# Streaming order and destinations of the second token block's input-projection chunks in the hybrid trunk

A Trainium2 kernel in raw Bass, reviewed for correctness before it was run.

## The reference

~~~python
import math
import jax, jax.numpy as jnp
from jax import lax
import numpy as np
D_MODEL = 1024
BATCH = 1
SEQ = 256
DEPTH = 2
CHUNK = 64
N_META = 16
BLOCK_Q = 128
MIX_WIDTH = D_MODEL
A_HEADS = 8
A_HEAD_DIM = (MIX_WIDTH // 2) // A_HEADS
A_WIDTH = A_HEADS * A_HEAD_DIM
B_GROUPS = 8
B_WIDTH = MIX_WIDTH // 2
B_CONV = 3
AB_IN = 3 * A_WIDTH + 3 * B_WIDTH
CF_INNER = D_MODEL
CF_CONV = 31
PEER_HEADS = 8
PEER_KEY_DIM = 256
PEER_HALF = PEER_KEY_DIM // 2
N_KEYS = 128
N_EXPERTS = N_KEYS * N_KEYS
PEER_TOPK = 16
PEER_BLOCK = 128
N_EVEN = (DEPTH + 1) // 2
N_ODD = DEPTH // 2
EPS = 1e-6
kernel_name = "hybrid_stickbreak_shortconv_conformer_peer"
def rmsnorm(x, g):
    xf = x.astype(jnp.float32)
    y = xf * lax.rsqrt(jnp.mean(xf * xf, axis=-1, keepdims=True) + EPS) * g.astype(jnp.float32)
    return y.astype(x.dtype)
def layernorm(x, g, b):
    xf = x.astype(jnp.float32)
    mu = jnp.mean(xf, axis=-1, keepdims=True)
    var = jnp.mean(jnp.square(xf - mu), axis=-1, keepdims=True)
    y = (xf - mu) * lax.rsqrt(var + EPS) * g.astype(jnp.float32) + b.astype(jnp.float32)
    return y.astype(x.dtype)
def causal_depthwise_conv(x, w):
    K, C = w.shape
    return lax.conv_general_dilated(
        x, w[:, None, :].astype(x.dtype), window_strides=(1,), padding=[(K - 1, 0)],
        dimension_numbers=('NWC', 'WIO', 'NWC'), feature_group_count=C)
def stick_breaking_attention(q, k, v):
    B, H, L, dh = q.shape
    nb = L // BLOCK_Q
    qb = q.reshape(B, H, nb, BLOCK_Q, dh).transpose(2, 0, 1, 3, 4)
    key_pos = jnp.arange(L)
    scale = 1.0 / math.sqrt(dh)
    def block(args):
        q_blk, start = args
        z = jnp.einsum('bhqd,bhkd->bhqk', q_blk, k).astype(jnp.float32) * scale
        q_pos = start + jnp.arange(BLOCK_Q)
        mask = key_pos[None, :] < q_pos[:, None]
        log_beta = jax.nn.log_sigmoid(z)
        log_not = jnp.where(mask, jax.nn.log_sigmoid(-z), 0.0)
        log_w = log_beta + lax.cumsum(log_not, axis=3, reverse=True) - log_not
        w = jnp.where(mask, jnp.exp(log_w), 0.0)
        return jnp.einsum('bhqk,bhkd->bhqd', w.astype(v.dtype), v)
    out = lax.map(block, (qb, jnp.arange(nb, dtype=jnp.int32) * BLOCK_Q))
    return out.transpose(1, 2, 0, 3, 4).reshape(B, H, L, dh)
def mixer_ab(y, w_in, conv_w, w_out):
    B, L, _ = y.shape
    proj = y @ w_in
    q, k, v, gate_b, gate_c, h = jnp.split(proj, 6, axis=-1)
    to_heads = lambda t: t.reshape(B, L, A_HEADS, A_HEAD_DIM).transpose(0, 2, 1, 3)
    a_out = stick_breaking_attention(to_heads(q), to_heads(k), to_heads(v))
    a_out = a_out.transpose(0, 2, 1, 3).reshape(B, L, A_WIDTH)
    b_out = gate_b * causal_depthwise_conv(gate_c * h, conv_w)
    return jnp.concatenate([a_out, b_out], axis=-1) @ w_out
def mixer_conformer(y, w_pw1, b_pw1, conv_w, conv_b, ln_g, ln_b, w_pw2, b_pw2):
    z = y @ w_pw1 + b_pw1
    a, g = jnp.split(z, 2, axis=-1)
    z = a * jax.nn.sigmoid(g)
    z = causal_depthwise_conv(z, conv_w) + conv_b
    z = jax.nn.silu(layernorm(z, ln_g, ln_b))
    return z @ w_pw2 + b_pw2
def peer(y, w_q, sub_keys, u, v):
    B, L, D = y.shape
    T = B * L
    yt = y.reshape(T, D)
    q = (yt @ w_q).reshape(T, PEER_HEADS, 2, PEER_HALF)
    s = jnp.einsum('thpc,pnc->thpn', q, sub_keys).astype(jnp.float32)
    val, idx = lax.top_k(s, PEER_TOPK)
    cand = val[:, :, 0, :, None] + val[:, :, 1, None, :]
    cand_idx = idx[:, :, 0, :, None] * N_KEYS + idx[:, :, 1, None, :]
    top_val, top_pos = lax.top_k(cand.reshape(T, PEER_HEADS, PEER_TOPK * PEER_TOPK), PEER_TOPK)
    expert = jnp.take_along_axis(cand_idx.reshape(T, PEER_HEADS, -1), top_pos, axis=-1)
    gate = jax.nn.softmax(top_val, axis=-1).astype(y.dtype)
    nb = T // PEER_BLOCK
    def block(args):
        xb, eb, gb = args
        ub = jnp.take(u, eb, axis=0)
        act = gb * jax.nn.gelu(jnp.einsum('thkd,td->thk', ub, xb), approximate=False)
        vb = jnp.take(v, eb, axis=0)
        return jnp.einsum('thk,thkd->td', act, vb)
    out = lax.map(block, (yt.reshape(nb, PEER_BLOCK, D),
                          expert.reshape(nb, PEER_BLOCK, PEER_HEADS, PEER_TOPK),
                          gate.reshape(nb, PEER_BLOCK, PEER_HEADS, PEER_TOPK)))
    return out.reshape(B, L, D)
def setup_inputs(seed: int = 0) -> dict:
    key = jax.random.key(seed)
    ks = jax.random.split(key, 20)
    n = lambda k, shape, s: jax.random.normal(k, shape, jnp.float32) * s
    D = D_MODEL
    return {
        "x": n(ks[0], (BATCH, SEQ, D), 1.0),
        "meta_tokens": n(ks[1], (N_META, D), 1.0),
        "mix_norm_g": 1.0 + n(ks[2], (DEPTH, D), 0.02),
        "ffn_norm_g": 1.0 + n(ks[3], (DEPTH, D), 0.02),
        "final_norm_g": 1.0 + n(ks[4], (D,), 0.02),
        "ab_w_in": n(ks[5], (N_EVEN, D, AB_IN), D ** -0.5),
        "ab_conv_w": n(ks[6], (N_EVEN, B_CONV, B_WIDTH), B_CONV ** -0.5),
        "ab_w_out": n(ks[7], (N_EVEN, MIX_WIDTH, D), MIX_WIDTH ** -0.5),
        "cf_w_pw1": n(ks[8], (N_ODD, D, 2 * CF_INNER), D ** -0.5),
        "cf_b_pw1": n(ks[9], (N_ODD, 2 * CF_INNER), 0.02),
        "cf_conv_w": n(ks[10], (N_ODD, CF_CONV, CF_INNER), CF_CONV ** -0.5),
        "cf_conv_b": n(ks[11], (N_ODD, CF_INNER), 0.02),
        "cf_ln_g": 1.0 + n(ks[12], (N_ODD, CF_INNER), 0.02),
        "cf_ln_b": n(ks[13], (N_ODD, CF_INNER), 0.02),
        "cf_w_pw2": n(ks[14], (N_ODD, CF_INNER, D), CF_INNER ** -0.5),
        "cf_b_pw2": n(ks[15], (N_ODD, D), 0.02),
        "peer_w_q": n(ks[16], (DEPTH, D, PEER_HEADS * PEER_KEY_DIM), D ** -0.5),
        "peer_sub_keys": n(ks[17], (DEPTH, 2, N_KEYS, PEER_HALF), PEER_HALF ** -0.5),
        "peer_u": n(ks[18], (DEPTH, N_EXPERTS, D), D ** -0.5),
        "peer_v": n(ks[19], (DEPTH, N_EXPERTS, D), PEER_HEADS ** -0.5),
    }
def reference(x, meta_tokens, mix_norm_g, ffn_norm_g, final_norm_g, ab_w_in, ab_conv_w,
              ab_w_out, cf_w_pw1, cf_b_pw1, cf_conv_w, cf_conv_b, cf_ln_g, cf_ln_b,
              cf_w_pw2, cf_b_pw2, peer_w_q, peer_sub_keys, peer_u, peer_v):
    B, S, D = x.shape
    L = S + N_META
    Lp = -(-L // BLOCK_Q) * BLOCK_Q
    h = jnp.concatenate([
        jnp.broadcast_to(meta_tokens.astype(x.dtype)[None], (B, N_META, D)),
        x,
        jnp.zeros((B, Lp - L, D), x.dtype)], axis=1)
    for i in range(DEPTH):
        y = rmsnorm(h, mix_norm_g[i])
        if i % 2 == 0:
            j = i // 2
            h = h + mixer_ab(y, ab_w_in[j], ab_conv_w[j], ab_w_out[j])
        else:
            j = i // 2
            h = h + mixer_conformer(y, cf_w_pw1[j], cf_b_pw1[j], cf_conv_w[j], cf_conv_b[j],
                                    cf_ln_g[j], cf_ln_b[j], cf_w_pw2[j], cf_b_pw2[j])
        y = rmsnorm(h, ffn_norm_g[i])
        h = h + peer(y, peer_w_q[i], peer_sub_keys[i], peer_u[i], peer_v[i])
    h = rmsnorm(h, final_norm_g)
    return h[:, N_META:N_META + S, :]
_drawn_inputs = setup_inputs
def setup_inputs(seed=0):
    import zlib
    import numpy as np
    out = dict(_drawn_inputs(seed))
    spreads = {}
    factors = {'final_norm_g': 2.882,
     'cf_b_pw1': 3.456,
     'cf_ln_g': 3.454,
     'cf_ln_b': 3.677,
     'cf_b_pw2': 2.72}
    for name, (base, spread) in spreads.items():
        noise = np.random.default_rng([zlib.crc32(name.encode()), seed]).standard_normal(out[name].shape)
        drawn = base * np.exp(spread * noise) if base else spread * noise
        out[name] = __import__('jax').numpy.asarray(drawn.astype(out[name].dtype))
    for name, factor in factors.items():
        out[name] = (out[name] * factor).astype(out[name].dtype)
    return out
~~~

## The kernel before

This version read memory that it had not written, or went out of bounds:

~~~text
RuntimeError: Attempt to read data for sbuf tensor side (id: 45) accessed memory that's uninitialized
~~~

Parts that the change does not touch are left out, as marked.

~~~python
import concourse.bass as bass
from concourse import mybir
from contextlib import ExitStack
P = 128
D = 1024
C = D // P
META, SEQ = 16, 256
L = META + SEQ
AH, AW = 8, D // 2
DH, AC = AW // AH, AW // P
KC, CK = 3, 31
H, NK, NE = 8, 128, 16384
TOPK = 16
GT = P // H
NG = L // GT
EPS = 1e-6
LOW = -3.0e38
NB = 4
R = 12
NDIAG = 20
IN_ORDER = [0, 4, 1, 5, 2, 6, 3, 7, 8, 9, 10, 11, 16, 20, 17, 21, 18, 22, 19, 23, 12, 13, 14, 15]
TA = P
PAR = {}
NPAR = 0
for _name, _n in (("mix_g", 2 * C), ("ffn_g", 2 * C), ("fin_g", C), ("ab_w", KC * AC), ("pw1_b", 2 * C), ("cv_b", C),
                  ("ln_g", C), ("ln_b", C), ("pw2_b", C), ("conv", C * CK), ("keys", 4 * NK)):
    PAR[_name] = NPAR
    NPAR += _n
def hybrid_trunk(nc, xT, smalls, wall, uv, out):
    f32, u32 = mybir.dt.float32, mybir.dt.uint32
    ALU, ACT = mybir.AluOpType, mybir.ActivationFunctionType
    AX = mybir.AxisListType.X
    TB = L - TA
    T2 = L - 2 * P
    ZW = 2 * TB + T2
    HH = AH // 2
    G0, G1 = NG, SEQ // GT
    N = G0 + G1
    GF = TA // GT
    GA = 9
    BLOCKS = [(0, GA * GT, META), (GA * GT, L - GA * GT, GA * GT)]
    STEP0 = [GA, G0]
    NSIDE = 7
    DVECONV, PECONV = (0, 1, 2), (3, 4, 5, 6, 7)
    TAPS = [(c, k) for c in PECONV for k in range(CK)]
    def place(n):
        return n if n < G0 else n - G0 + 1
    def layer_of(n):
        return int(n >= G0)
    def window(n, q):
        for w in range(2):
            if 0 <= 4 * (n - STEP0[w]) + q < 4 * NSIDE:
                return w, 4 * (n - STEP0[w]) + q
        return 0, -1
    FRONT = {-3: [("inB", k) for k in range(4)], -2: [("inB", k) for k in range(4, 8)], -1: [("inB", k) for k in range(8, 12)],
             0: [("inB", 12), ("inB", 13)], 1: [("inB", 14), ("inB", 15)],
             2: [("inB", 16), ("inB", 17), ("vt", 0), ("vt", 1)],
             3: [("inB", 18), ("inB", 19), ("z", 0), ("z", 1)], 4: [("inB", 20), ("inB", 21)],
             5: [("z", 2), ("z", 3), ("suf", 0), ("suf", 1)], 6: [("inB", 22), ("inB", 23)],
             7: [("av", 0), ("z", 4), ("z", 5), ("suf", 2), ("suf", 3)],
             9: [("av", 1), ("z", 6), ("z", 7), ("suf", 4), ("suf", 5)],
             11: [("av", 2), ("suf", 6), ("suf", 7)], 13: [("av", 3)], 19: [("ssB", 0)]}
    for k in range(8):
        FRONT.setdefault(14 + k // 2, []).append(("outB", k))
    for k in range(16):
        FRONT.setdefault(21 + k // 3, []).append(("qB", k))
    JOB = {}
    for name, count in (("inA", 24), ("outA", 8), ("qA", 16)):
        for k in range(count):
            JOB[name, k] = len(JOB)
    for u in sorted(FRONT):
        for job in FRONT[u]:
            JOB[job] = len(JOB)
    for w in range(2):
        for name, count in (("ss%d", 1), ("pw1%d", 16), ("conv%d", len(PECONV)), ("mean%d", 1), ("var%d", 1), ("pw2%d", 8),
                            ("ns%d", 1), ("q1%d", 16)):
            for k in range(count):
                JOB[name % w, k] = len(JOB)
    STREAM = [(k, JOB["inA", k]) for k in range(24)] + [(24 + k, JOB["outA", k]) for k in range(8)]
    WQ0 = 32
    LOADED = {job: i for i, (_, job) in enumerate(STREAM)}
    IN_B = list(range(12, 24)) + list(range(8, 12)) + list(range(8))
    for name, rows_, count in (("inB", IN_B, 24), ("outB", range(24, 32), 8), ("qB", range(32, 48), 16)):
        for k in range(count):
            LOADED[JOB[name, k]] = len(STREAM)
            STREAM.append((rows_[k], JOB[name, k]))
    for w in range(2):
        for name, row, count in (("pw1%d", 48, 16), ("pw2%d", 64, 8), ("q1%d", 72, 16)):
            for k in range(count):
                LOADED[JOB[name % w, k]] = len(STREAM)
                STREAM.append((row + k, JOB[name % w, k]))
    ctx = ExitStack()
    with ctx:
        def sb(name, shape, dt=f32):
            return ctx.enter_context(nc.sbuf_tensor(name, shape, dt))
        def sem(name):
            return ctx.enter_context(nc.semaphore(name))
        ring = sb("ring", [P, R, 2 * D])
        flat = ring[:, :, :].rearrange("p a b -> p (a b)")
        def carver(flat):
            room = [0]
            def carve(*shape):
                n = 1
                for s in shape:
                    n *= s
                a = flat[:, room[0]:room[0] + n]
                room[0] += n
                assert room[0] <= flat.shape[1]
                if len(shape) == 1:
                    return a
                return a.rearrange("p (a b) -> p a b", b=shape[1])
            return carve, room
        wring = sb("wring", [P, NB, C, P])
        hT = sb("hT", [P, C, L])
        yT = sb("yT", [P, C, L])
        qT = sb("qT", [P, 2, NG, H, GT])
        params = sb("params", [P, NPAR])
        ident = sb("ident", [P, P])
        ones = sb("ones", [P, P])
        tri = sb("tri", [P, P])
        above = sb("above", [P, P])
        bar = sb("bar", [P, P])
        sel = sb("sel", [P, GT])
        sel4 = sb("sel4", [P, GT])
        iota16 = sb("iota16", [P, TOPK])
        epsc = sb("epsc", [P, 1])
        rstd = sb("rstd", [P, L])
        yg = sb("yg", [P, C, H, GT])
        val = sb("val", [P, 2, TOPK])
        idx = sb("idx", [P, 2, TOPK], u32)
        idxf = sb("idxf", [P, 2, TOPK])
        rest = sb("rest", [P, 2, NK])
        cand = sb("cand", [P, TOPK, TOPK])
        cand2 = sb("cand2", [P, TOPK, TOPK])
        topv = sb("topv", [P, TOPK])
        topp = sb("topp", [P, TOPK], u32)
        posu = sb("posu", [P, 2, TOPK], u32)
        posf = sb("posf", [P, 2, TOPK])
        hot = sb("hot", [P, 2, TOPK, TOPK])
        picked = sb("picked", [P, 2, TOPK])
        expert = sb("expert", [P, 2, TOPK], u32)
        negm = sb("negm", [P, 1])
        gexp = sb("gexp", [P, 2, TOPK])
        gsum = sb("gsum", [P, 2])
        grec = sb("grec", [P, 1])
        dots = sb("dots", [P, TOPK])
        gel = sb("gel", [P, TOPK])
        coef = sb("coef", [P, TOPK])
        mix = sb("mix", [P, TOPK, 2 * GT])
        osb = sb("osb", [P, D])
        BW = BLOCKS[0][1]
        side_ = sb("side", [P, 8448])
        xs = sb("xs", [P, BW])
        rs = sb("rs", [P, BW])
        fsq = sb("fsq", [P, C, GT])
        fsum = sb("fsum", [P, GT])
        frs = sb("frs", [P, GT])
        fo = sb("fo", [P, 2, C, GT])
        carve, room = carver(side_)
        sqb = carve(C, BW)
        diag = carve(NDIAG, P)
        gz = carve(C, L + CK - 1)
        ga = carve(4, BW)
        sg = carve(4, BW)
        cv = carve(C, P)
        mu = carve(P)
        carve, room = carver(side_)
        vtok = carve(3, AW)
        kT = carve(AC, L)
        mixT = carve(C, TB)
        qB = carve(AC, TB)
        free = room[0]
        sqB0 = carve(C, TB)
        room[0] = free
        gate = carve(12, TB)
        cxB = carve(AC, TB + KC - 1)
        ctB = carve(AC, TB)
        vB = carve(AC, TB)
        room[0] = free
        ZB = carve(4, ZW)
        AB = carve(4, ZW)
        SB = carve(4, ZW)
        room[0] = free
        sqB = carve(C, TB)
        carve, room = carver(flat[:, 0:8 * D])
        sq = carve(C, TA)
        hg2 = carve(C, TA)
        Z = carve(AH, TA)
        A = carve(AH, TA)
        S = carve(AH, TA)
        qA = carve(AC, TA)
        vA = carve(AC, TA)
        gc = carve(AC, TA)
        cx = carve(AC, TA + KC - 1)
        ct = carve(AC, TA)
        wq0 = flat[:, 8 * D:24 * D].rearrange("p (k c n) -> p k c n", c=C, n=P)
        ps = ctx.enter_context(nc.psum_tensor("ps", [P, 8, 512], f32))
        yrep = ps[:, 2:4, :].rearrange("p a b -> p (a b)")
        psc = ps[:, 4, 0:2 * NK]
        po = ps[:, 5:7, :]
        pt = ps[:, 7, 0:C * GT].rearrange("p (c t) -> p c t", t=GT)
        pf = ps[:, 7, C * GT:C * GT + GT]
        def par(name, i):
            return params[:, PAR[name] + i:PAR[name] + i + 1]
        keysT = params[:, PAR["keys"]:PAR["keys"] + 4 * NK].rearrange("p (s k) -> p s k", k=NK)
        convT = params[:, PAR["conv"]:PAR["conv"] + C * CK].rearrange("p (c k) -> p c k", k=CK)
        def tokens(n):
            return slice(place(n) * GT, place(n) * GT + GT)
        s_x = [sem("s_x0"), sem("s_x1"), sem("s_x2")]
        s_par = sem("s_par")
        s_w = [sem(f"s_w{b}") for b in range(NB)]
        s_wq = [sem(f"s_wq{i}") for i in range(8)]
        s_const = sem("s_const")
        s_pad = sem("s_pad")
        s_sel = sem("s_sel")
        s_mask = sem("s_mask")
        s_sqx = sem("s_sqx")
        s_ssx = sem("s_ssx")
        s_rmx = sem("s_rmx")
        s_yx = sem("s_yx")
        s_zp = sem("s_zp")
        s_zeB = sem("s_zeB")
        s_lnB = sem("s_lnB")
        s_sB = sem("s_sB")
        s_lw2 = sem("s_lw2")
        s_lwB = sem("s_lwB")
        s_ewB = sem("s_ewB")
        s_bB = sem("s_bB")
        s_resB = sem("s_resB")
        s_sqB = sem("s_sqB")
        s_rmB = sem("s_rmB")
        s_fsum = sem("s_fsum")
        s_hg = sem("s_hg")
        s_sq = sem("s_sq")
        s_ss = sem("s_ss")
        s_rms = sem("s_rms")
        s_chain = sem("s_chain")
        s_proj = sem("s_proj")
        s_bank = [sem("s_bank0"), sem("s_bank1")]
        s_vt = sem("s_vt")
        s_vte = sem("s_vte")
        s_z = sem("s_z")
        s_ze = sem("s_ze")
        s_act = sem("s_act")
        s_ln = sem("s_ln")
        s_sp = sem("s_sp")
        s_suf = sem("s_suf")
        s_lw = sem("s_lw")
        s_ew = sem("s_ew")
        s_av = sem("s_av")
        s_ave = sem("s_ave")
        s_b = sem("s_b")
        s_res = sem("s_res")
        s_sq2 = sem("s_sq2")
        s_hg2 = sem("s_hg2")
        s_y = sem("s_y")
        s_yg = sem("s_yg")
        s_yr = sem("s_yr")
        s_sc = sem("s_sc")
        s_psc = sem("s_psc")
        s_top = sem("s_top")
        s_exp = sem("s_exp")
        s_idx = sem("s_idx")
        s_g = [sem(f"s_g{i}") for i in range(R)]
        s_dot = sem("s_dot")
        s_gel = sem("s_gel")
        s_m = sem("s_m")
        s_vm = sem("s_vm")
        s_oe = sem("s_oe")
        s_ot = sem("s_ot")
        s_ha = sem("s_ha")
        s_ga = sem("s_ga")
        s_gz = sem("s_gz")
        s_dg = sem("s_dg")
        s_dgu = sem("s_dgu")
        s_cv = sem("s_cv")
        s_mu = sem("s_mu")
        s_xc = sem("s_xc")
        s_bsq = sem("s_bsq")
        s_rt = sem("s_rt")
        s_xn = sem("s_xn")
        s_sz = sem("s_sz")
# ... lines 283 to 288 left out
        Y_MIX = [3, 5]
        Y_FFN = [4, 6]
# ... lines 291 to 338 left out
        def _(act):
# ... lines 340 to 387 left out
            def gates_(k):
# ... lines 389 to 393 left out
                elif k < 16:
                    dst = vB[:, k - 12, :]
                elif IN_B[k] < AC:
                    dst = qB[:, IN_B[k], :]
                else:
                    dst = kT[:, IN_B[k] - AC, TA:L]
                act.copy(dst, src).then_inc(s_bank[m % 2], 1)
            def scores_out(h):
# ... lines 402 to 830 left out
        def _(dve):
# ... lines 832 to 867 left out
            for k in range(24):
                m, row = JOB["inA", k], IN_ORDER[k]
                src = ps[:, m % 2, 0:TA]
                dve.wait_ge(s_proj, m + 1)
# ... lines 872 to 1205 left out
def kernel(**inputs):
# ... lines 1207 to 1224 left out
    pairs = [k for c in range(C) for k in (c, C + c)]
    wall = _np.concatenate([chunks(a["ab_w_in"][0], IN_ORDER), chunks(a["ab_w_out"][0], range(8)),
                            chunks(a["peer_w_q"][0], range(16)), chunks(a["cf_w_pw1"][0], pairs),
                            chunks(a["cf_w_pw2"][0], range(8)), chunks(a["peer_w_q"][1], range(16))], axis=0)
# ... lines 1229 to 1231 left out
    for name, v in (("xT", xT), ("smalls", smalls), ("wall", wall), ("uv", uv)):
        v = _np.ascontiguousarray(v)
        arrays[f"in_{name}_dram"] = v
        args.append(nc.dram_tensor(f"in_{name}_dram", v.shape, _mybir.dt.from_np(v.dtype), kind="ExternalInput").ap())
    args.append(nc.dram_tensor("out_0_dram", (SEQ // GT, P, C * GT), _mybir.dt.float32, kind="ExternalOutput").ap())
# ... lines 1237 to 1241 left out
~~~

## The change

The first layer's input projection runs in two token blocks: tokens 0–127 up front, and the remaining 144 tokens interleaved with later work through the `FRONT` schedule. The change makes the second block produce its q and k chunks in alternating order, as the first block does. Each pair of heads then has both of its operands in `qB` and `kT` before its scores are computed, so `("z", 0)` no longer reads a part of `side` that has not been written.

~~~diff
--- before.py
+++ after.py
@@ -78,9 +78,9 @@
                 JOB[name % w, k] = len(JOB)
     STREAM = [(k, JOB["inA", k]) for k in range(24)] + [(24 + k, JOB["outA", k]) for k in range(8)]
     WQ0 = 32
     LOADED = {job: i for i, (_, job) in enumerate(STREAM)}
-    IN_B = list(range(12, 24)) + list(range(8, 12)) + list(range(8))
+    IN_B = list(range(12, 24)) + list(range(8, 12)) + IN_ORDER[:8]
     for name, rows_, count in (("inB", IN_B, 24), ("outB", range(24, 32), 8), ("qB", range(32, 48), 16)):
         for k in range(count):
             LOADED[JOB[name, k]] = len(STREAM)
             STREAM.append((rows_[k], JOB[name, k]))
~~~

## The check

The check is the build for the chip, then a run in the instruction-level simulator with its race detector on. The run must end, and the outputs must be finite and agree with the reference within bounds. The ways it can end:

A. it passes
B. a data race: two accesses to the same memory (SBUF, PSUM or DRAM) that nothing orders, a PSUM bank conflict among them
C. a semaphore race: a wait that different increments can meet, or an increment or clear that is not ordered with a wait and can change what the wait sees
D. deadlock or hang: instructions wait on each other for ever, whether the build finds the cycle, the simulator stops, or the run times out
E. NaN or inf turns up in an output or on the way
F. wrong values: finite, but they differ from the reference by more than the check allows
G. a read of memory that was never written or still holds another tile's data, or an access out of bounds
H. the build refuses the kernel: no space, an operand or instruction that the hardware rules do not allow, or a check of the builder such as low-precision accumulation
I. the chip stops the program with an error

## The review, before the run

`IN_B` has two visible uses. It gives the weight row that is streamed for each `inB` job (`STREAM.append((rows_[k], JOB[name, k]))`), and it gives the slot that ScalarE copies the result into (`qB[:, IN_B[k], :]` or `kT[:, IN_B[k] - AC, TA:L]`). Both uses need tracing.

**The earlier uninitialised read.** `FRONT` puts `inB` 16–17 at step 2, `inB` 18–19 with `z` 0–1 at step 3, and `inB` 20–21 at step 4.
- With `range(8)`, jobs 16–19 filled `qB` slots 0–3. `kT[:, 0, TA:L]` came only from job 20, after `z` 0 in program order, so the error fits.
- Now jobs 16..23 fill qB0, kT0, qB1, kT1, qB2, kT2, qB3, kT3.
- Each head is 64 wide, so heads 0–1 need chunk 0, from jobs 16–17. Heads 2–3 at step 5 need jobs 18–19, and heads 4–5 at step 7 need jobs 20–21. Heads 6–7 at step 9 need jobs 22–23.
- The projection alternates two banks (`m % 2`). If reuse waits on `s_bank`, issuing job 19 implies that job 17 was evacuated, so `z` 0 is covered. The last pair is covered in the same way, because `av` 0 and `z` 4 at step 7 reuse the banks of jobs 22 and 23.

**Counts and order.** `IN_B` is still a permutation of 0..23. `JOB` numbers, `LOADED` positions, the length of `STREAM`, ring slots and increments per bank are all unchanged. `act.copy(dst, src).then_inc(s_bank[m % 2], 1)` still fires once per job. No new hang or semaphore race comes from the edit.

**Space and shapes.** `AC` is 4, so `qB` indices run 0..3 and `kT` indices 0..3, all in bounds. `kT` is 4×272 wide and `TA:L` is 144 columns, matching `TB`. `qB` and `kT` lie below `free` in the carve, so `ZB`, `AB` and `SB` do not overwrite them. A 144-column fp32 result fits one PSUM bank.

**Which weights a row holds.** This is the least trusted place. The host builds the first 24 rows of `wall` with `chunks(a["ab_w_in"][0], IN_ORDER)`, so wall row r holds column chunk `IN_ORDER[r]`. Block A confirms this: it streams row k, and DVE takes `row = IN_ORDER[k]` as the chunk identity.

Block B streams row `IN_B[k]` but stores by `IN_B[k]` as if that were the chunk number. The chunk really computed is `IN_ORDER[IN_B[k]]`:
- k=16: row 0, chunk 0 (q0) → qB0, correct.
- k=17: row 4, chunk 2 (q2) → kT0, should be k0.
- k=18: row 1, chunk 4 (k0) → qB1, should be q1.
- k=19: row 5, chunk 6 (k2) → kT1, should be k1.
- k=20: row 2, chunk 1 (q1) → qB2, should be q2.
- k=21: row 6, chunk 3 (q3) → kT2, should be k2.
- k=22: row 3, chunk 5 (k1) → qB3, should be q3.
- k=23: row 7, chunk 7 (k3) → kT3, correct.

Applying `IN_ORDER[:8]` to rows that are already interleaved permutes them a second time. Rows `range(8)` already gave the alternating data; the destination should have used `IN_ORDER[IN_B[k]]`. The v rows 8–11 are fixed points of `IN_ORDER` and are correct. The gate rows 12–23 keep their earlier order.

**Effect.** Every head pair of block B has a wrong q or a wrong k for tokens 128–271. The projected chunks have similar magnitudes, so the scores stay ordinary and finite and no NaN is expected. The stick-breaking weights no longer match the reference ones. The error enters the residual stream, then PEER's top-k choice, for output rows 112–255 of 256. That is far beyond rounding.

**Remaining doubt.** The rest of the block B path may not have run to the end before, so a second uninitialised read (the 16-key tile of `ZB`/`SB`) or a race on the overlaid `side` buffers could come first. No shown line points to one.

Chances: A 5%, B 6%, C 2%, D 3%, E 2%, F 73%, G 8%, H 1%, I 0%.

Forecast: F

## The result

The version gave wrong values.

~~~text
output 0 (1, 256, 1024): relative error 5.817e-01 (under 2e-2 is asked for); farthest at (0, 245, 232): -6.298187732696533 for 4.587326526641846
~~~

## The repair

A later version passed the same check. Against the failing version:

~~~diff
--- before.py
+++ after.py
@@ -74,19 +74,19 @@
     for w in range(2):
         for name, count in (("ss%d", 1), ("pw1%d", 16), ("conv%d", len(PECONV)), ("mean%d", 1), ("var%d", 1), ("pw2%d", 8),
                             ("ns%d", 1), ("q1%d", 16)):
             for k in range(count):
                 JOB[name % w, k] = len(JOB)
     STREAM = [(k, JOB["inA", k]) for k in range(24)] + [(24 + k, JOB["outA", k]) for k in range(8)]
     WQ0 = 32
     LOADED = {job: i for i, (_, job) in enumerate(STREAM)}
     IN_B = list(range(12, 24)) + list(range(8, 12)) + IN_ORDER[:8]
-    for name, rows_, count in (("inB", IN_B, 24), ("outB", range(24, 32), 8), ("qB", range(32, 48), 16)):
+    for name, rows_, count in (("inB", [IN_ORDER.index(c) for c in IN_B], 24), ("outB", range(24, 32), 8), ("qB", range(32, 48), 16)):
         for k in range(count):
             LOADED[JOB[name, k]] = len(STREAM)
             STREAM.append((rows_[k], JOB[name, k]))
     for w in range(2):
         for name, row, count in (("pw1%d", 48, 16), ("pw2%d", 64, 8), ("q1%d", 72, 16)):
             for k in range(count):
                 LOADED[JOB[name % w, k]] = len(STREAM)
                 STREAM.append((row + k, JOB[name % w, k]))
     ctx = ExitStack()
~~~

## Why

**Two numberings.** Row r of `wall` in its first 24 rows holds column chunk `IN_ORDER[r]`, because the host builds it with `chunks(a["ab_w_in"][0], IN_ORDER)`. Block A respects this: it streams row k and takes `row = IN_ORDER[k]` as the chunk. Block B used one number for both meanings. `IN_B[k]` was streamed as a row (`STREAM.append((rows_[k], JOB[name, k]))`) and then read as a chunk by the copy (`dst = qB[:, IN_B[k], :]`, `dst = kT[:, IN_B[k] - AC, TA:L]`). The chunk computed by job k was therefore `IN_ORDER[IN_B[k]]`, while the q and k copies (jobs 16–23) filed it as chunk `IN_B[k]`.

**q and k.** In the failing version jobs 16–23 name 0, 4, 1, 5, 2, 6, 3, 7. As rows, these hold chunks 0, 2, 4, 6, 1, 3, 5, 7. Only job 16 (q0) and job 23 (k3) landed in the right place. kT0 received q2, qB1 received k0, kT1 received k2, qB2 received q1, kT2 received q3 and qB3 received k1.

**Gates.** Jobs 0–11 streamed rows 12–23, which hold chunks 16, 20, 17, 21, 18, 22, 19, 23, 12, 13, 14, 15. The body of `gates_` is not shown, but the repair changes these rows and no consumer. The passing version delivers chunks 12–23 in natural order to the same consumer. So the gate_b, gate_c and h data of block B were also misplaced in the failing version, and this predates the change. The v rows 8–11 map to themselves and were right.

**The message.** Every wrong operand is a finite projection of similar size, so the run ends with finite outputs. Output row 245 is token 261 after the 16 meta tokens, inside block B (tokens 128–271). That fits a fault confined to block B's projection, which then passes through the residual and the later layer to give the relative error of 5.817e-01.

**The repair.** It streams `[IN_ORDER.index(c) for c in IN_B]` and leaves `IN_B` as pure chunk numbers.
- For jobs 16–23 the rows become 0..7, the same rows as before the change. Their copies are now filed under 0, 4, 1, 5, 2, 6, 3, 7, which are the chunks those rows hold.
- For jobs 0–11 the rows become 20, 21, 22, 23, 12, 14, 16, 18, 13, 15, 17, 19, which hold chunks 12–23 in order.
- For jobs 12–15 nothing changes.

This is a cure: each product now carries the weights that its destination names. The `outB` and `qB` entries on the same line are unchanged, and their rows were built with `range(8)` and `range(16)`, so they have no part in the fault. Job numbers, stream positions and counts stay as they were.

**The change under review.** Its alternating order did its own work: the uninitialised read of `side` is gone and the run reached the comparison. The order before it would also have filed k0 under qB1, so it too would have given wrong values had it run on (not run).

**Not settled.** Nothing shown separates how much of the error came from attention and how much from the gate branch.

## On a chip

The fault would do the same harm on a chip: the wrong weight columns are chosen when the program is built, so the hardware would finish with finite, wrong outputs and raise nothing. This rests on the code; no chip run is shown.

## The review in hindsight

The forecast and the cause were right. The deciding step was composing the two tables, "The chunk really computed is `IN_ORDER[IN_B[k]]`", and writing out all eight q and k jobs.

There is one real flaw. The review closed the other half of the table with "The gate rows 12–23 keep their earlier order." Keeping an earlier order does not make it correct, since the version before had never reached the comparison. The same formula applied to jobs 0–11 gives 16, 20, 17, 21, 18, 22, 19, 23, 12, 13, 14, 15. That is a second mismatch to settle against `gates_`, whose body is left out.

It matters for the remedy. The review's suggestion that "the destination should have used `IN_ORDER[IN_B[k]]`" addresses q and k alone. The repair on the streaming side corrects the gates as well.

## What to carry to other kernels

When a host array is stored in a permuted order, decide for each index whether it is a storage row or a logical chunk, and convert exactly once. For any change of order, write out stored row, content and destination for every job, including those the change leaves alone. A version that stopped earlier on another error is no evidence that its untouched parts were right. Finite data filed in the wrong slot can pass the memory and ordering checks, as it did here, and then shows in the comparison; in the version before, the same mismatch left `kT` unwritten and showed first as an uninitialised read.
